# A change to a kernel

A Trainium2 kernel in raw Bass. Each change is traced through the code before it is run; then its result is given, and at the end why.

## The inputs

From the reference program:

~~~python
D_MODEL = 1024
BATCH = 1
SEQ = 1024
DEPTH = 1
MIX_WIDTH = D_MODEL
SB_HEADS = 8
SB_HEAD_DIM = 64
SB_WIDTH = SB_HEADS * SB_HEAD_DIM
SB_SCALE = SB_HEAD_DIM ** -0.5
MLA_HEADS = 4
QK_NOPE = 128
QK_ROPE = 64
V_DIM = 128
Q_LORA = 256
KV_LORA = 128
MLA_WIDTH = MLA_HEADS * V_DIM
MLA_SCALE = (QK_NOPE + QK_ROPE) ** -0.5
ROPE_BASE = 10000.0
IN_COLS = 3 * SB_WIDTH + Q_LORA + KV_LORA + QK_ROPE
D_FF = 4 * D_MODEL
BLOCK_Q = 128
NORM_EPS = 1e-6
_first_inputs = first_inputs
_narrow_inputs = first_inputs
DEPTH_2 = 2
BLOCK = 128
HEAD_DIM = 64
N_HEADS_FOX = 16
N_HEADS_DIL = 16
WIDTH_FOX = N_HEADS_FOX * HEAD_DIM
WIDTH_DIL = N_HEADS_DIL * HEAD_DIM
DIL_PATTERNS = ((128, 1), (512, 4), (2048, 16))
N_HEADS_RET = 4
RET_QK_DIM = 256
RET_V_DIM = 512
RET_CHUNK = 128
ROT_BASE = 10000.0
EPS = 1e-6
NEG = -1e30
N_EVEN = (DEPTH_2 + 1) // 2
N_ODD = DEPTH_2 // 2
EVEN_IN = 4 * WIDTH_FOX + N_HEADS_FOX + 4 * WIDTH_DIL
EVEN_MIX = WIDTH_FOX + WIDTH_DIL
f32 = jnp.float32
def setup_inputs(seed=0):
    out = dict(first_inputs(seed))
    for name, value in second_inputs(seed + 1).items():
        if name != "x":
            out[name + "_2"] = value
    return out
def setup_inputs(seed=0):
    import zlib
    import numpy as np
    out = dict(_drawn_inputs(seed))
    spreads = {}
    factors = {'even_norm_2': 8.0, 'even_b_f_2': 3.947, 'odd_norm_2': 64.0, 'final_norm_2': 7.38}
    for name, (base, spread) in spreads.items():
        noise = np.random.default_rng([zlib.crc32(name.encode()), seed]).standard_normal(out[name].shape)
        drawn = base * np.exp(spread * noise) if base else spread * noise
        out[name] = __import__('jax').numpy.asarray(drawn.astype(out[name].dtype))
    for name, factor in factors.items():
        out[name] = (out[name] * factor).astype(out[name].dtype)
    return out
~~~

## The kernel

This version passes the check below. Parts that the changes do not touch are left out, as marked.

~~~python
from contextlib import ExitStack
import numpy as np
import concourse.bass as bass
from concourse import mybir
ALU = mybir.AluOpType
ACT = mybir.ActivationFunctionType
F32 = mybir.dt.float32
FR = mybir.dt.float32r
BF16 = mybir.dt.bfloat16
I32 = mybir.dt.int32
P = 128
SEQ = 1024
D = 1024
KT = D // P
TT = SEQ // P
HALF = 512
EPS = 1e-6
NEG = -1e30
SB_HEADS, SB_DIM = 8, 64
SB_WIDTH = SB_HEADS * SB_DIM
MLA_HEADS, NOPE, ROPE, V_DIM = 4, 128, 64, 128
Q_LORA, KV_LORA = 256, 128
# ... lines 23 to 30 left out
RET_HEADS, RET_QK, RET_V = 4, 256, 512
# ... lines 32 to 39 left out
        self.sem = sem
        self.base = 0
    def at(self, v):
        return v + self.base
    def close(self, counts):
        self.base += counts
# ... lines 46 to 58 left out
    decay = np.where(late >= 0, gamma[:, None, None] ** np.maximum(late, 0)[None], 0.0) * RET_QK ** -0.5
    rf = np.zeros((P, 2), np.float32)
    i = r % (ROPE // 2)
    rf[:, 0] = (np.float32(10000.0) ** (-(i.astype(np.float32)) / np.float32(ROPE // 2))).astype(np.float32)
    rf[:, 1] = np.where(r % ROPE < ROPE // 2, -1.0, 1.0)
    return dict(causal=causal, dilated=dilated, ret_cos=np.cos(ang).astype(np.float32),
                ret_sin=np.sin(ang).astype(np.float32), decay=decay.astype(np.float32), rope=rf)
def program(nc, x, positions, attn_norm_g, w_in, q_a_norm_g, w_q_b, kv_a_norm_g, w_kv_b, sb_out_norm_g,
            mla_out_norm_g, w_o, mlp_norm_g, w_up, w_down, final_norm_g, even_norm, even_w_in, even_b_f,
            even_w_out, odd_norm, odd_w_in, odd_w_out, final_norm_2, out):
    top = ExitStack()
    def sem(name):
        return Mark(top.enter_context(nc.semaphore(name)))
    def allocator(ctx, stage):
        def sb(name, shape, dt=F32):
            return ctx.enter_context(nc.sbuf_tensor(f"{stage}_{name}", shape, dt))
        return sb
    sb0 = allocator(top, "all")
# ... lines 77 to 82 stand in the diff
    squares_dve = sem("squares_dve")
    mean_sq = sem("mean_sq")
    ln_done = sem("ln_done")
    root = sem("root")
    newton = sem("newton")
    normed = sem("normed")
    turned = sem("turned")
    hi_done = sem("hi_done")
    lo_done = sem("lo_done")
    w_raw = [sem(f"w_raw{i}") for i in range(5)]
    w_go = sem("w_go")
    w_hi = sem("w_hi")
    w_lo = sem("w_lo")
    w_used = sem("w_used")
    dense_done = sem("dense_done")
    dense_out = sem("dense_out")
    added = sem("added")
    doubled = sem("doubled")
# ... lines 101 to 143 left out
    H = nc.dram_tensor("scratch_h", [SEQ, D], F32).ap()
# ... lines 145 to 149 left out
    UH = sb0("u_hi", [P, KT, SEQ], FR)
    UL = sb0("u_lo", [P, KT, SEQ], FR)
    ident = sb0("ident", [P, P])
# ... lines 153 to 155 left out
    x2 = x.rearrange("b s d -> (b s) d")
    out2 = out.rearrange("b s d -> (b s) d")
    flat = lambda g: g.rearrange("a n -> (a n)")
    one = lambda g: g.rearrange("a k n -> (a k) n")
# ... lines 160 to 162 left out
    with nc.Block() as block:
        @block.scalar
        def _(act):
            load_exp_and_ln()
        @block.sync
        def _(sp):
            sp.sem_inc(stored.sem, 16)
        @block.vector
        def _(dve):
            for m in h_out:
                dve.sem_inc(m.sem, 16)
            dve.sem_inc(head_out.sem, 1)
            dve.sem_inc(y_out.sem, 1)
        @block.gpsimd
        def _(pool):
            nc.gpsimd.memset(ident[:], 0.0).then_inc(step_pool.sem, 1)
            nc.gpsimd.memset(mask_causal[:], 0.0).then_inc(step_pool.sem, 1)
            nc.gpsimd.memset(mask_strict[:], 0.0).then_inc(step_pool.sem, 1)
            pool.wait_ge(step_pool.sem, step_pool.at(3))
            nc.gpsimd.affine_select(out=ident[:], in_=ident[:], compare_op=ALU.not_equal, fill=1.0, base=0,
                                    pattern=[[-1, P]], channel_multiplier=1).then_inc(step_pool.sem, 1)
            nc.gpsimd.affine_select(out=mask_causal[:], in_=mask_causal[:], compare_op=ALU.is_ge, fill=NEG,
                                    base=0, pattern=[[-1, P]], channel_multiplier=1)
            nc.gpsimd.affine_select(out=mask_strict[:], in_=mask_strict[:], compare_op=ALU.is_gt, fill=NEG,
                                    base=0, pattern=[[-1, P]], channel_multiplier=1)
            pool.wait_ge(step_pool.sem, step_pool.at(4))
            nc.gpsimd.tensor_copy(ident16[:], ident[:]).then_inc(step_pool.sem, 1)
# ... lines 190 to 197 left out
        nc.scalar.activation(r, ln, ACT.Exp, scale=-0.5).then_inc(root.sem, 1)
# ... lines 199 to 214 left out
    def norm_stage(stage, segments, src=None, resident=None, dest=None, in_place=False, hi=None, lo=None, save=None,
                   ahead=None, opening=True, beside=None):
        ctx = ExitStack()
        sb = allocator(ctx, stage)
        ns = len(segments)
        W = sum(w for _, w, _ in segments)
        groups = [range(k, min(k + 4, W // P)) for k in range(0, W // P, 4)]
        ng = len(groups)
        xt = resident if src is None else sb("x", [P, TT, W])
        turning = hi is not None
        gains = sb("gains", [P, W])
        junk = sb("junk", [P, W])
        xn = sb("xn", [P, 2, W])
        stat = sb("stat", [P, 5, ns, TT])
        ss, v, ln, r, q = (stat[:, i] for i in range(5))
# ... lines 230 to 232 left out
        def place(t, g):
            return (slice(None), slice(groups[g][0], groups[g][-1] + 1), slice(t * P, t * P + P))
        block = nc.Block()
        with block:
            @block.sync
            def _(sp):
                for c0, w, g in segments:
                    sp.dma_start(gains[:, c0:c0 + w], g.partition_broadcast(P)).then_inc(gain_in.sem, 16)
                if src is not None:
                    rows = src.rearrange("(t p) d -> p t d", p=P)
                    for i in range(4):
                        sp.dma_start(xt[:, 2 * i:2 * i + 2, :], rows[:, 2 * i:2 * i + 2, :])\
                            .then_inc(tile_in[i].sem, 16)
                if ahead is not None:
                    w, per, unit = ahead
                    for u in range(w.slots):
                        w_load(sp, w, 0, per, u, unit(0, u))
                if save is not None:
                    sp.dma_start(save.rearrange("(t p) d -> p t d", p=P), xt[:]).then_inc(stored.sem, 16)
                    sp.wait_ge(stored.sem, stored.at(16))
                if dest is not None:
                    to = dest.rearrange("(t p) d -> p t d", p=P)
                    for t in range(TT):
                        sp.wait_ge(normed.sem, normed.at(t + 1))
# ... lines 257 to 260 left out
            def _(pool):
                if ahead is not None:
                    w, per, unit = ahead
                    w_open_pool(pool, w)
                    for u in range(w.slots):
                        w_split(pool, w, 0, per, u, fresh=True)
                if beside is not None:
                    beside(pool)
            @block.scalar
            def _(act):
                for t in range(0, TT, 2):
                    if src is not None:
                        act.wait_ge(tile_in[t // 2].sem, tile_in[t // 2].at(16))
                    if t:
                        act.wait_ge(squares.sem, squares.at(t // 2 * ns))
                    for s, (c0, w, g) in enumerate(segments):
                        nc.scalar.activation(junk[:, c0:c0 + w], xt[:, t, c0:c0 + w], ACT.Square,
                                             accum_out=ss[:, s, t:t + 1]).then_inc(squares.sem, 1)
                rstd_chain_act(act, v, ln, r)
                if turning:
                    for t in range(TT):
                        for g in range(ng):
                            n = ng * t + g
                            act.wait_ge(turned.sem, turned.at(n + 1))
                            nc.scalar.activation(hi[place(t, g)], banks(n), ACT.Copy).then_inc(hi_done.sem, 1)
            @block.vector
            def _(dve):
                for t in range(1, TT, 2):
                    if src is not None:
                        dve.wait_ge(tile_in[t // 2].sem, tile_in[t // 2].at(16))
                    if t > 1:
                        dve.wait_ge(squares_dve.sem, squares_dve.at(t // 2 * ns))
                    for s, (c0, w, g) in enumerate(segments):
                        nc.vector.tensor_tensor_reduce(out=xn[:, 0, c0:c0 + w], in0=xt[:, t, c0:c0 + w],
                                                       in1=xt[:, t, c0:c0 + w], scale=1.0, scalar=0.0, op0=ALU.mult,
                                                       op1=ALU.add, accum_out=ss[:, s, t:t + 1])\
                            .then_inc(squares_dve.sem, 1)
                dve.wait_ge(squares.sem, squares.at(TT // 2 * ns))
                dve.wait_ge(squares_dve.sem, squares_dve.at(TT // 2 * ns))
                for s, (c0, w, g) in enumerate(segments):
                    last = nc.vector.tensor_scalar(v[:, s, :], ss[:, s, :], 1.0 / w, EPS, ALU.mult, ALU.add)
                last.then_inc(mean_sq.sem, 1)
                rstd_chain_dve(dve, v, r, q)
                dve.wait_ge(gain_in.sem, gain_in.at(16 * ns))
                def scale(t):
                    if dest is not None and t >= 2:
                        dve.wait_ge(h_out[t % 2].sem, h_out[t % 2].at(16 * (t // 2 + 1)))
                    for s, (c0, w, g) in enumerate(segments):
                        last = nc.vector.scalar_tensor_tensor(
                            out=xt[:, t, c0:c0 + w] if in_place else xn[:, t % 2, c0:c0 + w], in0=xt[:, t, c0:c0 + w],
                            scalar=r[:, s, t:t + 1], in1=gains[:, c0:c0 + w],
                            op0=ALU.mult, op1=ALU.mult)
                    last.then_inc(normed.sem, 1)
                if src is not None:
                    for i in range(4):
                        dve.wait_ge(tile_in[i].sem, tile_in[i].at(16))
                scale(0)
                scale(1)
                for t in range(TT):
                    if turning:
                        for g in range(ng):
                            n = ng * t + g
                            dve.wait_ge(hi_done.sem, hi_done.at(n + 1))
                            nc.vector.tensor_tensor(lo[place(t, g)], banks(n), hi[place(t, g)].bitcast(F32),
                                                    ALU.subtract).then_inc(lo_done.sem, 1)
                    if t + 2 < TT:
                        scale(t + 2)
            @block.tensor
            def _(pe):
                if ahead is not None:
                    w_open_pe(pe, ahead[0], opening)
                if turning:
                    for t in range(TT):
                        pe.wait_ge(normed.sem, normed.at(t + 1))
                        for g in range(ng):
                            n = ng * t + g
                            if n >= 4:
                                pe.wait_ge(lo_done.sem, lo_done.at(n - 3))
                            for c, k in enumerate(groups[g]):
                                last = nc.tensor.transpose(ps[:, n % 4, c * P:c * P + P],
                                                           xn[:, t % 2, k * P:k * P + P], ident[:])
                            last.then_inc(turned.sem, 1)
        gain_in.close(16 * ns)
        if src is not None:
            for m in tile_in:
                m.close(16)
        if save is not None:
            stored.close(16)
        squares.close(TT // 2 * ns)
        squares_dve.close(TT // 2 * ns)
        rstd_close()
        normed.close(TT)
        if turning:
            turned.close(ng * TT)
            hi_done.close(ng * TT)
            lo_done.close(ng * TT)
# ... lines 357 to 362 stand in the diff
            self.parts = parts
        def __getitem__(self, at):
            rows, s, columns = at
            return self.parts[s][rows, columns]
    class Weights:
        def __init__(self, sb, slots, base=None):
            old = base.slots if base else 0
            self.slots = slots
            raw = sb("w_raw", [P, slots - old, SEQ])
            hi = sb("w_hi", [P, slots - old, SEQ], FR)
            lo = sb("w_lo", [P, slots - old, SEQ], FR)
            self.raw, self.hi, self.lo = (Slots((parts.parts if base else []) + [t[:, s, :] for s in range(slots - old)])
                                          for parts, t in zip((base.raw, base.hi, base.lo) if base else (0, 0, 0),
                                                              (raw, hi, lo)))
    def w_load(sp, w, it, per, u, parts):
        sp.wait_ge(w_lo.sem, w_lo.at(it * per + u + 1))
        for dst, src in parts(w.raw[:, u % w.slots, :]):
            sp.dma_start(dst, src).then_inc(w_raw[u % w.slots].sem, 16)
    def w_open_pool(pool, w):
        pool.sem_inc(w_lo.sem, w.slots)
    def w_open_pe(pe, w, opening=True):
        pe.sem_inc(w_used.sem, w.slots - (1 if opening else 0))
    def w_split(pool, w, it, per, u, loads=1, fresh=False):
        s = u % w.slots
        uses = per // w.slots
        pool.wait_ge(w_raw[s].sem, w_raw[s].at((it * uses + u // w.slots + 1) * 16 * loads))
        if not fresh:
            pool.wait_ge(w_used.sem, w_used.at(it * per + u + 1))
        pool.sem_inc(w_go.sem, 1)
        nc.gpsimd.tensor_copy(w.hi[:, s, :], w.raw[:, s, :]).then_inc(w_hi.sem, 1)
        pool.wait_ge(w_hi.sem, w_hi.at(it * per + u + 1))
        nc.gpsimd.tensor_tensor(w.lo[:, s, :], w.raw[:, s, :], w.hi[:, s, :].bitcast(F32),
                                ALU.subtract).then_inc(w_lo.sem, 1)
    def w_arrived(pe, w, it, per, u):
        pe.wait_ge(w_lo.sem, w_lo.at(it * per + u + 1 + w.slots))
    def w_close(w, rounds, per, opening=True):
        w_lo.close(rounds * per + w.slots)
        w_used.close(rounds * per + w.slots - (1 if opening else 0))
# ... lines 401 to 403 left out
    def w_load_all(sp, w, rounds, per, unit, ahead):
        if not ahead:
            with sp.Fori(0, rounds) as it:
                for u in range(per):
                    w_load(sp, w, it, per, u, unit(it, u))
# ... lines 409 to 427 left out
    def product(dst, lhs, rhs, first, last, opens=False):
# ... lines 429 to 447 left out
    def pair_unit(weight, bases):
        return lambda it, u: cols(weight, it * P + bases[u])
    def out_unit(weight):
        rows = weight.rearrange("(k p) n -> p k n", p=P)
        return lambda it, u: lambda raw: [(raw.rearrange("p (k c) -> p k c", c=HALF),
                                           rows[:, 2 * u:2 * u + 2, bass.ds(it * HALF, HALF)])]
    def mlp_unit(up, down):
        drows = down.rearrange("(k p) n -> p k n", p=P)
        n = HALF // P
        def unit(it, u):
            if u < n:
                return cols(up, it * HALF + u * P)
            half, pair = divmod(u - n, 2)
            return lambda raw: [(raw.rearrange("p (k c) -> p k c", c=HALF),
                                 drows[:, bass.ds(it * n + 2 * pair, 2), half * HALF:(half + 1) * HALF])]
        return unit
    def ret_unit(weight):
        rows = weight.rearrange("(k p) n -> p k n", p=P)
        qk_w, v_w = RET_HEADS * RET_QK, RET_HEADS * RET_V
        def unit(it, u):
            if u < 4:
                a, base = u % 2, qk_w * (u // 2)
                return lambda raw: [(raw.rearrange("p (k c) -> p k c", c=RET_QK),
                                     rows[:, 4 * a:4 * a + 4, bass.ds(it * RET_QK + base, RET_QK)])]
            return cols(weight, it * RET_V + (2 * qk_w + (u - 4) * P if u < 8 else 2 * qk_w + v_w + (u - 8) * P))
        return unit
    def stick_stage(stage, rounds, weight, bases, w):
        ctx = ExitStack()
        sb = allocator(ctx, stage)
        per = 3
        ND = 2 * per
        KN, QN, VN = (sb(name, [P, SEQ]) for name in ("k_next", "q_next", "v_next"))
        NEXT = (KN, QN, VN)
        QHL, KHH, KLO = (sb(name, [P, 2, SEQ], FR) for name in ("q_hi_lo", "k_hi_hi", "k_lo"))
        V = sb("v", [P, 2, TT, P])
# ... lines 483 to 535 left out
        block = nc.Block()
        with block:
            @block.sync
            def _(sp):
                for p in range(1, rounds):
                    for u in range(per):
                        w_load(sp, w, p, per, u, cols(weight, p * P + bases[u]))
# ... lines 543 to 677 left out
            def _(act):
                def take_half(p, n, src):
# ... lines 680 to 688 left out
                    nc.scalar.activation(NEXT[u][:, half * HALF:(half + 1) * HALF], src, ACT.Copy,
                                         scale=SB_DIM ** -0.5 if u == 1 else 1.0).then_inc(dense_out.sem, 1)
# ... lines 691 to 842 left out
    def even_stage(stage, kinds, rounds, weight, bases, b_f, w, after):
        ctx = ExitStack()
        sb = allocator(ctx, stage)
        per = 4
        total = rounds * len(kinds)
        starts = [i * rounds for i in range(len(kinds))]
        QN, KN, VN, GN = (sb(name, [P, SEQ]) for name in ("q_next", "k_next", "v_next", "g_next"))
        NEXT = (QN, KN, VN, GN)
        QHL, KHH, KLO = (sb(name, [P, 2, SEQ], FR) for name in ("q_hi_lo", "k_hi_hi", "k_lo"))
        GT, GE = sb("gT", [P, SEQ]), sb("ge", [P, SEQ])
        NS = 16
        GROUPS = 4
# ... lines 855 to 869 left out
        stat = sb("stat", [P, 4, NS])
# ... lines 871 to 915 left out
        block = nc.Block()
        with block:
            @block.sync
            def _(sp):
                for dst, src in cols(weight, 4 * WIDTH)(f_raw):
                    sp.dma_start(dst, src).then_inc(w_raw[4].sem, 16)
                sp.dma_start(fb[:], b_f).then_inc(table_in.sem, 16)
                for u in range(w.slots, per):
                    w_load(sp, w, 0, per, u, cols(weight, bases[0][u]))
                for i, (start, cs) in enumerate(zip(starts, bases)):
                    with sp.Fori(0 if i else 1, rounds) as it:
                        for u in range(per):
                            w_load(sp, w, it + start if start else it, per, u, cols(weight, it * P + cs[u]))
                sp.wait_ge(w_lo.sem, w_lo.at(total * per + w.slots))
                for u in range(w.slots):
                    for dst, src in after(0, u)(w.raw[:, u, :]):
                        sp.dma_start(dst, src).then_inc(w_raw[u].sem, 16)
# ... lines 933 to 1005 left out
            def _(pe):
# ... lines 1007 to 1107 left out
                def forget():
                    pe.wait_ge(forget_w.sem, forget_w.at(2))
                    hi, lo = (f.rearrange("p b c -> p (b c)") for f in (f_hi, f_lo))
# ... lines 1111 to 1133 left out
            def _(act):
                act.dma_start(dilated[:], tables["dilated"]).then_inc(gain_in.sem, 16)
                def take_half(pair, n, bank):
                    u, half = n // 2, n % 2
                    act.wait_ge(dense_done.sem, dense_done.at(ND * pair + n + 1))
                    nc.scalar.activation(NEXT[u][:, half * HALF:(half + 1) * HALF], ps[:, bank, :], ACT.Copy,
                                         scale=SB_DIM ** -0.5 if u == 0 else 1.0).then_inc(dense_out.sem, 1)
# ... lines 1141 to 1150 left out
                def split_of(pair, hh, i):
                    src, dst = ((QN, QHL), (KN, KHH), (KN, KHH))[i]
                    out_rows = main(1 - hh) if i == 2 else main(hh)
                    nc.scalar.activation(dst[out_rows, hh, :], src[main(hh), :], ACT.Copy).then_inc(split_hi.sem, 1)
                def v_hi(pair, g, bank):
# ... lines 1156 to 1158 left out
                    rows = bank.rearrange("p (t c) -> p t c", c=P)
# ... lines 1160 to 1283 left out
            def _(dve):
# ... lines 1285 to 1303 left out
                def v_lo(pair, g, bank):
                    dve.wait_ge(v_out_act.sem, v_out_act.at(2 * pair + g + 1))
                    rows = bank.rearrange("p (t c) -> p t c", c=P)
# ... lines 1307 to 1436 left out
    def low_stage(stage, weight, C, KR, RC, RS, kept, load_after):
        ctx = ExitStack()
        sb = allocator(ctx, stage)
        w = Weights(sb, 5, kept)
        c0 = 3 * SB_WIDTH
# ... lines 1442 to 1460 left out
        block = nc.Block()
        with block:
            @block.sync
            def _(sp):
                sp.dma_start(pos[:], positions.rearrange("b s -> (b s)").partition_broadcast(P))\
                    .then_inc(step_pos.sem, 16)
                sp.dma_start(rf[:], tables["rope"]).then_inc(step_pos.sem, 16)
                for u in range(5):
                    w_load(sp, w, 0, 5, u, units[u])
                load_after(sp)
                sp.wait_ge(table_in.sem, table_in.at(32))
            @block.gpsimd
            def _(pool):
                w_open_pool(pool, w)
                for u in range(5):
                    w_split(pool, w, 0, 5, u, loads[u])
# ... lines 1477 to 1495 left out
            def _(act):
                act.wait_ge(step_dve.sem, step_dve.at(9))
                nc.scalar.activation(RS[:], A[:], ACT.Sin).then_inc(step_act.sem, 1)
                act.wait_ge(step_dve.sem, step_dve.at(18))
                nc.scalar.activation(RC[:], B[:], ACT.Sin).then_inc(step_act.sem, 1)
                for n in range(6):
                    u, half = n // 2, n % 2
                    act.wait_ge(dense_done.sem, dense_done.at(n + 1))
                    nc.scalar.activation(CT[:, u, half * HALF:half * HALF + HALF], ps[:, n % 6, :], ACT.Copy)\
                        .then_inc(dense_out.sem, 1)
                for t in range(TT):
                    act.wait_ge(turned.sem, turned.at(t + 1))
                    nc.scalar.activation(C[:, t, :], ps[:, 6 + t % 2, 0:3 * P], ACT.Copy).then_inc(hi_done.sem, 1)
                load_exp_and_ln()
# ... lines 1510 to 1568 left out
    def latent_weights(raw, WH, WL, XH, XL):
# ... lines 1570 to 1575 left out
        def split(pool):
# ... lines 1577 to 1579 left out
            for i, (W_, X_) in enumerate(((WH, XH), (WL, XL))):
                pool.wait_ge(step_pool.sem, step_pool.at(1 + i))
                for it in range(2):
                    for k in range(2):
                        v = W_[:, k * QW:(k + 1) * QW].rearrange("p (h c) -> p h c", c=NOPE + ROPE)
                        src = v[:, 2 * it:2 * it + 2, NOPE:NOPE + ROPE]
# ... lines 1586 to 1621 left out
        block = nc.Block()
# ... lines 1623 to 1699 left out
    def latent_stage(stage, QN, KN, QRP, KRH, KRL, V, rows, x, g_sb):
        ctx = ExitStack()
        sb = allocator(ctx, stage)
# ... lines 1703 to 1706 left out
        stat = sb("stat", [P, 4, MLA_HEADS * TT])
        top_, nb, tot, inv = (stat[:, i, :] for i in range(4))
        W = SB_WIDTH
        gains = sb("gains", [P, W])
        junk, xn = sb("junk", [P, W]), sb("xn", [P, 2, W])
        sums = sb("sums", [P, 5, TT])
        ss, v, ln, r, q = (sums[:, i, :] for i in range(5))
# ... lines 1714 to 1752 left out
        block = nc.Block()
        with block:
            @block.sync
            def _(sp):
                sp.dma_start(bias[:], tables["causal"]).then_inc(table_in.sem, 16)
                sp.dma_start(gains[:], g_sb.partition_broadcast(P)).then_inc(gain_in.sem, 16)
                of = OM.rearrange("(t p) d -> p t d", p=P)
                for i in range(4):
                    sp.dma_start(x[:, 2 * i:2 * i + 2, :], of[:, 2 * i:2 * i + 2, 0:W]).then_inc(tile_in[i].sem, 16)
# ... lines 1762 to 1866 left out
            def _(dve):
                def bounded(long, c):
# ... lines 1869 to 1873 left out
                    nc.vector.tensor_tensor_reduce(
                        out=probs_of(long, c), in0=scores_of(long)[:, 0:n], in1=bias[:, (TT - 1 - qt) * P:SEQ],
                        scale=1.0, scalar=-3e38, op0=ALU.add, op1=ALU.max, accum_out=top_[:, s])\
# ... lines 1877 to 1901 left out
                def scale(t):
# ... lines 1903 to 1906 left out
                def lo_of(t):
                    dve.wait_ge(hi_done.sem, hi_done.at(t + 1))
                    at = (slice(None), slice(0, W // P), slice(t * P, t * P + P))
                    nc.vector.tensor_tensor(UL[at], TURN.rearrange("p (k c) -> p k c", c=P), UH[at].bitcast(F32),
                                            ALU.subtract).then_inc(lo_done.sem, 1)
# ... lines 1912 to 1960 left out
    def out_stage(stage, ktiles, weight, residual, X, from_dram, w, ahead):
        ctx = ExitStack()
        sb = allocator(ctx, stage)
        per = ktiles // 2
# ... lines 1965 to 1971 left out
        block = nc.Block()
        with block:
            @block.sync
            def _(sp):
                w_load_all(sp, w, 2, per, out_unit(weight), ahead)
            @block.gpsimd
            def _(pool):
                w_split_all(pool, w, 2, per, ahead)
# ... lines 1980 to 2016 left out
            def _(dve):
                dve.sem_inc(added.sem, TT)
                if from_dram:
                    for k in range(ktiles):
                        dve.wait_ge(hi_done.sem, hi_done.at(k + 1))
                        nc.vector.tensor_tensor(y(k)[1], yraw[:, k % 2, :], y(k)[0].bitcast(F32), ALU.subtract)\
                            .then_inc(lo_done.sem, 1)
                with dve.Fori(0, 2) as it:
                    for t in range(TT):
                        dve.wait_ge(dense_done.sem, dense_done.at(TT * it + t + 1))
                        dve.wait_ge(tile_in[t // 2].sem, tile_in[t // 2].at(16))
                        x_at = X[:, t, bass.ds(it * HALF, HALF)]
                        nc.vector.tensor_tensor(x_at, ps[:, t, :], x_at, ALU.add).then_inc(added.sem, 1)
# ... lines 2030 to 2040 left out
    def mlp_stage(stage, up, down, h, w):
        ctx = ExitStack()
        sb = allocator(ctx, stage)
        GT_ = 4
        rounds = D_FF // (GT_ * P)
        per = 2 * GT_
        XH = sb("hid_hi", [P, GT_, SEQ], FR)
        XL = sb("hid_lo", [P, GT_, SEQ], FR)
        A = sb("relu", [P, 2, HALF])
        B = sb("square", [P, 2, HALF])
        block = nc.Block()
        with block:
            @block.sync
            def _(sp):
                w_load_all(sp, w, rounds, per, mlp_unit(up, down), True)
            @block.gpsimd
            def _(pool):
                w_split_all(pool, w, rounds, per, True)
# ... lines 2059 to 2089 left out
            def _(act):
                with act.Fori(0, rounds) as it:
                    for n in range(8):
                        act.wait_ge(dense_done.sem, dense_done.at(8 * it + n + 1))
                        nc.scalar.activation(A[:, n % 2, :], ps[:, n % 4, :], ACT.Relu).then_inc(relu_done.sem, 1)
                        act.wait_ge(relu_done.sem, relu_done.at(8 * it + n + 1))
                        if n >= 2:
                            act.wait_ge(lo_done.sem, lo_done.at(8 * it + n - 1))
                        nc.scalar.activation(B[:, n % 2, :], A[:, n % 2, :], ACT.Square).then_inc(square_done.sem, 1)
# ... lines 2099 to 2122 left out
    def retention_stage(stage, weight, w):
        ctx = ExitStack()
        sb = allocator(ctx, stage)
        per = 12
# ... lines 2127 to 2133 left out
        V = sb("v", [P, TT, RET_V])
# ... lines 2135 to 2141 left out
        stat = sb("stat", [P, TT, 12])
        S = [ps[:, 0:2, :].rearrange("p b c -> p (b c)"), ps[:, 2:4, :].rearrange("p b c -> p (b c)")]
        block = nc.Block()
        with block:
            @block.sync
            def _(sp):
                sp.dma_start(COS[:], tables["ret_cos"]).then_inc(gain_in.sem, 16)
                sp.dma_start(SIN[:], tables["ret_sin"]).then_inc(gain_in.sem, 16)
                w_load_all(sp, w, RET_HEADS, per, ret_unit(weight), True)
            @block.gpsimd
            def _(pool):
                w_split_all(pool, w, RET_HEADS, per, True)
# ... lines 2154 to 2242 left out
            def _(act):
                with act.Fori(0, RET_HEADS) as it:
# ... lines 2245 to 2277 left out
                    act.dma_start(YT[bass.ds(it * NV, NV), :, :].rearrange("a p t -> p a t"), yT[:])\
                        .then_inc(stored.sem, 16)
                act.wait_ge(stored.sem, stored.at(16 * RET_HEADS))
            @block.vector
            def _(dve):
                dve.wait_ge(gain_in.sem, gain_in.at(32))
                with dve.Fori(0, RET_HEADS) as it:
                    for i, dst in enumerate((Q, K)):
                        for half in range(2):
# ... lines 2287 to 2294 left out
                            nc.vector.tensor_tensor(tmp[:, 0, :], odd, SIN[:, at], ALU.mult).then_inc(rot_step.sem, 1)
                            nc.vector.tensor_tensor(dst[:, 1, at], even, SIN[:, at], ALU.mult)\
                                .then_inc(rot_step.sem, 1)
                            nc.vector.tensor_tensor(tmp[:, 1, :], odd, COS[:, at], ALU.mult).then_inc(rot_step.sem, 1)
# ... lines 2299 to 2310 left out
                    def gate(j):
                        c = NV * it + j
                        dve.wait_ge(gate_exp.sem, gate_exp.at(4 * c + 3))
                        nc.vector.scalar_tensor_tensor(out=GE[:], in0=GT[:, j, :], scalar=0.0, in1=GE[:], op0=ALU.min,
                                                       op1=ALU.subtract).then_inc(gate_step.sem, 1)
# ... lines 2316 to 2324 left out
                    dve.wait_ge(table_in.sem, table_in.at(16 * it + 16))
# ... lines 2326 to 2330 left out
                    def gated_out(i):
                        at = slice(i * P, i * P + P)
                        dve.wait_ge(y_turned.sem, y_turned.at(TT * it + i + 1))
                        nc.vector.tensor_tensor(yT[:, :, at], ps[:, 4 + i % 2, :].rearrange("p (v c) -> p v c", c=P),
                                                GT[:, :, at], ALU.mult).then_inc(y_out.sem, 1)
# ... lines 2336 to 2338 left out
                    dve.wait_ge(stored.sem, stored.at(16 * it))
                    for i in range(TT):
# ... lines 2341 to 2349 left out
                        nc.vector.tensor_scalar(st[:, 8:9], st[:, 7:8], EPS, None, ALU.add).then_inc(stats_done.sem, 1)
# ... lines 2351 to 2353 left out
                        dve.wait_ge(root.sem, root.at(c + 1))
                        nc.vector.tensor_tensor(q, r, r, ALU.mult).then_inc(newton.sem, 1)
                        dve.wait_ge(newton.sem, newton.at(4 * c + 1))
                        nc.vector.tensor_tensor(q, q, v, ALU.mult).then_inc(newton.sem, 1)
                        dve.wait_ge(newton.sem, newton.at(4 * c + 2))
                        nc.vector.tensor_scalar(q, q, -0.5, 1.5, ALU.mult, ALU.add).then_inc(newton.sem, 1)
                        dve.wait_ge(newton.sem, newton.at(4 * c + 3))
                        nc.vector.tensor_tensor(r, r, q, ALU.mult).then_inc(newton.sem, 1)
                        dve.wait_ge(newton.sem, newton.at(4 * c + 4))
                        if i >= 2:
                            dve.wait_ge(y_turned.sem, y_turned.at(TT * it + i - 1))
                        nc.vector.tensor_scalar(YN[:, i % 2, :], o, st[:, 6:7], r, ALU.subtract, ALU.mult)\
                            .then_inc(normed.sem, 1)
# ... lines 2367 to 2371 left out
        gain_in.close(32)
        table_in.close(16 * R_)
        dense_done.close(24 * R_)
        dense_out.close(16 * R_)
        rot_step.close(24 * R_)
        v_turned.close(8 * R_)
        v_out_dve.close(8 * R_)
        gate_exp.close(4 * NV * R_)
        gate_step.close(2 * NV * R_)
        for m in (scores_ready, decayed, pv_done, ln_done, root, normed, y_turned, y_out):
            m.close(TT * R_)
        stats_done.close(3 * TT * R_)
        newton.close(4 * TT * R_)
        stored.close(16 * R_)
        ctx.close()
    def weights_for(stage, slots, base=None):
        ctx = ExitStack()
        return ctx, Weights(allocator(ctx, stage), slots, base)
# ... lines 2390 to 2396 stand in the diff
    kept, w = weights_for("kept", 2)
    residual = ExitStack()
    X = residual.enter_context(nc.sbuf_tensor("residual_1", [P, TT, D], F32))
    C = X[:, 0:3, :].rearrange("p a b -> p (a b)").rearrange("p (t c) -> p t c", t=TT)
    RC, RS, QR, TR = (X[:, i, :] for i in range(3, 7))
    raw = X[:, 5:8, :].rearrange("p a b -> p (a b)")[:, 0:LATENT_COLS]
    WH, WL = (U[:, 0:3, :].rearrange("p a b -> p (a b)")[:, 0:LATENT_COLS] for U in (UH, UL))
    XH, XL = (U[:, 3, :].rearrange("p (i j k c) -> p i j k c", i=2, j=2, k=2) for U in (UH, UL))
    QRP = UH[:, KT // 2:, :]
    KRH, KRL = UL[:, 4, :], UL[:, 5, :]
    mla = ExitStack()
    sbm = allocator(mla, "latent0")
    KR = sbm("k_rope", [P, SEQ])
    load_raw, split_raw = latent_weights(raw, WH, WL, XH, XL)
    low_stage("low", one(w_in), C, KR, RC, RS, w, load_raw)
    QN = sbm("qn", [P, MLA_HEADS, SEQ])
# ... lines 2413 to 2441 stand in the diff
        out_stage("wr", 2 * PAIRS, one(odd_w_out), H, X, True, w, False)
        norm_stage("nz", [(0, D, final_norm_2)], resident=X, dest=out2)
    kept.close()
    top.close()
_INS = ["x", "positions", "attn_norm_g", "w_in", "q_a_norm_g", "w_q_b", "kv_a_norm_g", "w_kv_b", "sb_out_norm_g",
        "mla_out_norm_g", "w_o", "mlp_norm_g", "w_up", "w_down", "final_norm_g", "even_norm_2", "even_w_in_2",
        "even_b_f_2", "even_w_out_2", "odd_norm_2", "odd_w_in_2", "odd_w_out_2", "final_norm_2"]
def kernel(**inputs):
    import numpy as _np
    import concourse.bacc as _bacc
    from concourse import mybir as _mybir
    from concourse.bass_utils import run_bass_kernel_spmd as _run
    nc = _bacc.Bacc("TRN2", target_bir_lowering=False, num_devices=1)
    arrays, args = {}, []
    for name in _INS:
        a = _np.ascontiguousarray(inputs[name])
        arrays[f"in_{name}_dram"] = a
        args.append(nc.dram_tensor(f"in_{name}_dram", a.shape, _mybir.dt.from_np(a.dtype), kind="ExternalInput").ap())
    args.append(nc.dram_tensor("out_0_dram", (1, SEQ, D), F32, kind="ExternalOutput").ap())
# ... lines 2461 to 2463 left out
~~~

## The check

Each version is built for the chip and then run in the instruction-level simulator with its race detector on. The run must end, and the outputs must be finite and agree with the reference within bounds. A version can fail by a data race, a semaphore race, a deadlock, NaN or inf, wrong values, a read of memory that it has not written, or a refusal by the build. The simulator fills memory that was never written with NaN and refuses most reads of bytes that still belong to an earlier tile. The race detector takes semaphore waits and drains, with what follows from them, as order. Queue order serves between TensorE's matmuls and transposes, except in the row-tile case below; on another engine it does not order a compute instruction's write after an earlier compute instruction's read, whatever the distance. It also counts as data races, when nothing orders them, two engines on one PSUM bank and 32-partition quadrant, reads included; two matmuls from different row tiles of one tiling mode into one bank and quadrant; and two Pool instructions in which different Q7 cores both read or both write the same 16 partitions, the cores being counted from each operand's start partition. A wait on an engine's compute instruction covers its earlier compute instructions. Most reads of SBUF or PSUM bytes last written under another tensor's name are refused, padding included.

## Change 1, to the kernel above

~~~diff
--- before.py
+++ after.py
@@ -77,6 +77,9 @@
     ps = top.enter_context(nc.psum_tensor("ps", [P, 8, HALF], F32))
     tile_in = [sem(f"tile_in{i}") for i in range(4)]
     gain_in = sem("gain_in")
+    gain_turned = sem("gain_turned")
+    gain_out = sem("gain_out")
+    rescaled = sem("rescaled")
     table_in = sem("table_in")
     stored = sem("stored")
     squares = sem("squares")
@@ -357,6 +360,234 @@
         if dest is not None:
             for m in h_out:
                 m.close(16 * (TT // 2))
+        ctx.close()
+    def turn_norm_stage(stage, segments, hi, lo, src=None, resident=None, save=None, ahead=None, opening=True,
+                        beside=None, diagonal=None, pre=None):
+        ctx = ExitStack()
+        sb = allocator(ctx, stage)
+        ns = len(segments)
+        W = sum(w for _, w, _ in segments)
+        NK = W // P
+        GROUPS = (range(0, TT // 2), range(TT // 2, TT))
+        GT_ = TT // 2
+        xt = resident if src is None else sb("x", [P, TT, W])
+        gain_rows = sb("gain_rows", [NK, P])
+        gains = sb("gains", [P, NK])
+        junk = sb("junk", [P, W])
+        junk_dve = sb("junk_dve", [P, W])
+        phases = 1 if pre is None else 2
+        stat = sb("stat", [P, 2 * phases, 5, ns, GT_])
+        scaled = sb("scaled", [P, TT, ns, P]) if diagonal is None else diagonal
+        pre_gains = None if pre is None else sb("pre_gains", [P, W])
+        LAST = 2 * (phases - 1)
+        def group_stat(j):
+            return (stat[:, j, i] for i in range(5))
+        def segment_of(k):
+            return next(s for s, (c0, w, g) in enumerate(segments) if c0 <= k * P < c0 + w)
+        def bank(n):
+            return ps[:, n % 8, :]
+        def place(n):
+            g, k = divmod(n, NK)
+            return (slice(None), k, slice(g * HALF, g * HALF + HALF))
+        block = nc.Block()
+        with block:
+            @block.sync
+            def _(sp):
+                for c0, w, g in segments:
+                    sp.dma_start(gain_rows[c0 // P:(c0 + w) // P, :], g.rearrange("(k p) -> k p", p=P))\
+                        .then_inc(gain_in.sem, 16)
+                if pre is not None:
+                    sp.dma_start(pre_gains[:], pre.partition_broadcast(P)).then_inc(table_in.sem, 16)
+                if src is not None:
+                    rows = src.rearrange("(t p) d -> p t d", p=P)
+                    for i in range(4):
+                        sp.dma_start(xt[:, 2 * i:2 * i + 2, :], rows[:, 2 * i:2 * i + 2, :])\
+                            .then_inc(tile_in[i].sem, 16)
+                if ahead is not None:
+                    w, per, unit = ahead
+                    for u in range(w.slots):
+                        w_load(sp, w, 0, per, u, unit(0, u))
+                if save is not None:
+                    if pre is not None:
+                        sp.wait_ge(rescaled.sem, rescaled.at(TT))
+                    sp.dma_start(save.rearrange("(t p) d -> p t d", p=P), xt[:]).then_inc(stored.sem, 16)
+                    sp.wait_ge(stored.sem, stored.at(16))
+            @block.gpsimd
+            def _(pool):
+                if ahead is not None:
+                    w, per, unit = ahead
+                    w_open_pool(pool, w)
+                    pool.wait_ge(mean_sq.sem, mean_sq.at(LAST + 2))
+                    for u in range(w.slots):
+                        w_split(pool, w, 0, per, u, fresh=True)
+                if beside is not None:
+                    beside(pool)
+            @block.scalar
+            def _(act):
+                def squared(g):
+                    ss, v, ln, r, q = group_stat(g)
+                    for i in (0, 2):
+                        t = GROUPS[g][i]
+                        if src is not None:
+                            act.wait_ge(tile_in[t // 2].sem, tile_in[t // 2].at(16))
+                        if t:
+                            act.wait_ge(squares.sem, squares.at(t // 2 * ns))
+                        for s, (c0, w, _) in enumerate(segments):
+                            nc.scalar.activation(junk[:, c0:c0 + w], xt[:, t, c0:c0 + w], ACT.Square,
+                                                 accum_out=ss[:, s, i:i + 1]).then_inc(squares.sem, 1)
+                def chain(j):
+                    ss, v, ln, r, q = group_stat(j)
+                    act.wait_ge(mean_sq.sem, mean_sq.at(j + 1))
+                    nc.scalar.activation(ln, v, ACT.Ln).then_inc(ln_done.sem, 1)
+                    act.wait_ge(ln_done.sem, ln_done.at(j + 1))
+                    nc.scalar.activation(r, ln, ACT.Exp, scale=-0.5).then_inc(root.sem, 1)
+                def squared_again(t):
+                    ss, v, ln, r, q = group_stat(2 + t // GT_)
+                    act.wait_ge(rescaled.sem, rescaled.at(t + 1))
+                    act.wait_ge(squares.sem, squares.at(TT // 2 * ns + t))
+                    nc.scalar.activation(junk[:], xt[:, t, :], ACT.Square, accum_out=ss[:, 0, t % GT_:t % GT_ + 1])\
+                        .then_inc(squares.sem, 1)
+                squared(0)
+                chain(0)
+                act.wait_ge(gain_turned.sem, gain_turned.at(1))
+                nc.scalar.activation(gains[:], bank(7)[:, 0:NK], ACT.Copy).then_inc(gain_out.sem, 1)
+                squared(1)
+                act.wait_ge(gain_out.sem, gain_out.at(1))
+                if pre is not None:
+                    chain(1)
+                    for t in range(GT_):
+                        squared_again(t)
+                    chain(2)
+                    squared_again(4)
+                    squared_again(5)
+                for n in range(2 * NK):
+                    if n == 1:
+                        if pre is not None:
+                            squared_again(6)
+                            squared_again(7)
+                        chain(LAST + 1)
+                    act.wait_ge(turned.sem, turned.at(n + 1))
+                    nc.scalar.activation(hi[place(n)], bank(n), ACT.Copy, scale=gains[:, n % NK:n % NK + 1])\
+                        .then_inc(hi_done.sem, 1)
+            @block.vector
+            def _(dve):
+                def squared(g):
+                    ss, v, ln, r, q = group_stat(g)
+                    for i in (1, 3):
+                        t = GROUPS[g][i]
+                        if src is not None:
+                            dve.wait_ge(tile_in[t // 2].sem, tile_in[t // 2].at(16))
+                        if t > 1:
+                            dve.wait_ge(squares_dve.sem, squares_dve.at(t // 2 * ns))
+                        for s, (c0, w, _) in enumerate(segments):
+                            nc.vector.tensor_tensor_reduce(out=junk_dve[:, c0:c0 + w], in0=xt[:, t, c0:c0 + w],
+                                                           in1=xt[:, t, c0:c0 + w], scale=1.0, scalar=0.0,
+                                                           op0=ALU.mult, op1=ALU.add, accum_out=ss[:, s, i:i + 1])\
+                                .then_inc(squares_dve.sem, 1)
+                    dve.wait_ge(squares.sem, squares.at((g + 1) * 2 * ns))
+                    dve.wait_ge(squares_dve.sem, squares_dve.at((g + 1) * 2 * ns))
+                    mean(g)
+                def mean(j):
+                    ss, v, ln, r, q = group_stat(j)
+                    for s, (c0, w, _) in enumerate(segments):
+                        last = nc.vector.tensor_scalar(v[:, s, :], ss[:, s, :], 1.0 / w, EPS, ALU.mult, ALU.add)
+                    last.then_inc(mean_sq.sem, 1)
+                def mean_again(g):
+                    dve.wait_ge(squares.sem, squares.at(TT // 2 * ns + (g + 1) * GT_))
+                    mean(2 + g)
+                def chain(j):
+                    ss, v, ln, r, q = group_stat(j)
+                    dve.wait_ge(root.sem, root.at(j + 1))
+                    dve.wait_ge(mean_sq.sem, mean_sq.at(j + 1))
+                    nc.vector.tensor_tensor(q, r, r, ALU.mult).then_inc(newton.sem, 1)
+                    dve.wait_ge(newton.sem, newton.at(4 * j + 1))
+                    nc.vector.tensor_tensor(q, q, v, ALU.mult).then_inc(newton.sem, 1)
+                    dve.wait_ge(newton.sem, newton.at(4 * j + 2))
+                    nc.vector.tensor_scalar(q, q, -0.5, 1.5, ALU.mult, ALU.add).then_inc(newton.sem, 1)
+                    dve.wait_ge(newton.sem, newton.at(4 * j + 3))
+                    nc.vector.tensor_tensor(r, r, q, ALU.mult).then_inc(newton.sem, 1)
+                    dve.wait_ge(newton.sem, newton.at(4 * j + 4))
+                def diagonals(g):
+                    ss, v, ln, r, q = group_stat(LAST + g)
+                    for i, t in enumerate(GROUPS[g]):
+                        for s in range(ns):
+                            last = nc.vector.tensor_scalar(scaled[:, t, s, :], ident[:], r[:, s, i:i + 1], None,
+                                                           ALU.mult)
+                        last.then_inc(normed.sem, 1)
+                def rescale(t):
+                    ss, v, ln, r, q = group_stat(t // GT_)
+                    nc.vector.scalar_tensor_tensor(out=xt[:, t, :], in0=xt[:, t, :],
+                                                   scalar=r[:, 0, t % GT_:t % GT_ + 1], in1=pre_gains[:],
+                                                   op0=ALU.mult, op1=ALU.mult).then_inc(rescaled.sem, 1)
+                def lo_of(n):
+                    k = n % NK
+                    dve.wait_ge(hi_done.sem, hi_done.at(n + 1))
+                    nc.vector.scalar_tensor_tensor(out=lo[place(n)], in0=bank(n), scalar=gains[:, k:k + 1],
+                                                   in1=hi[place(n)].bitcast(F32), op0=ALU.mult, op1=ALU.subtract)\
+                        .then_inc(lo_done.sem, 1)
+                squared(0)
+                chain(0)
+                if pre is None:
+                    diagonals(0)
+                squared(1)
+                if pre is not None:
+                    dve.wait_ge(table_in.sem, table_in.at(16))
+                    for t in range(4):
+                        rescale(t)
+                    chain(1)
+                    rescale(4)
+                    mean_again(0)
+                    rescale(5)
+                    chain(2)
+                    diagonals(0)
+                    rescale(6)
+                    rescale(7)
+                dve.wait_ge(gain_out.sem, gain_out.at(1))
+                for n in range(2 * NK):
+                    if pre is not None and n == 1:
+                        mean_again(1)
+                    if n == min(3, NK - 1):
+                        chain(LAST + 1)
+                        diagonals(1)
+                    lo_of(n)
+            @block.tensor
+            def _(pe):
+                if ahead is not None:
+                    w_open_pe(pe, ahead[0], opening)
+                pe.wait_ge(gain_in.sem, gain_in.at(16 * ns))
+                nc.tensor.transpose(bank(7)[:, 0:NK], gain_rows[:], ident[0:NK, 0:NK]).then_inc(gain_turned.sem, 1)
+                pe.wait_ge(gain_out.sem, gain_out.at(1))
+                for n in range(2 * NK):
+                    g, k = divmod(n, NK)
+                    if n >= 8:
+                        pe.wait_ge(lo_done.sem, lo_done.at(n - 7))
+                    for i, t in enumerate(GROUPS[g]):
+                        if k == 0:
+                            if src is not None:
+                                pe.wait_ge(tile_in[t // 2].sem, tile_in[t // 2].at(16))
+                            pe.wait_ge(normed.sem, normed.at(t + 1))
+                        last = nc.tensor.matmul(bank(n)[:, i * P:i * P + P], xt[:, t, k * P:k * P + P],
+                                                scaled[:, t, segment_of(k), :], start=True, stop=True)
+                    last.then_inc(turned.sem, 1)
+        gain_in.close(16 * ns)
+        gain_turned.close(1)
+        gain_out.close(1)
+        if src is not None:
+            for m in tile_in:
+                m.close(16)
+        if save is not None:
+            stored.close(16)
+        squares.close(TT // 2 * ns + (TT if pre is not None else 0))
+        squares_dve.close(TT // 2 * ns)
+        if pre is not None:
+            table_in.close(16)
+            rescaled.close(TT)
+        for m in (mean_sq, ln_done, root):
+            m.close(2 * phases)
+        newton.close(8 * phases)
+        normed.close(TT)
+        for m in (turned, hi_done, lo_done):
+            m.close(2 * NK)
         ctx.close()
     class Slots:
         def __init__(self, parts):
@@ -2390,7 +2621,7 @@
     bases = [SB_WIDTH, 0, 2 * SB_WIDTH]
     even_bases = [[i * WIDTH for i in range(4)], [DIL_BASE + i * WIDTH for i in range(4)]]
     held, w = weights_for("sb", 3)
-    norm_stage("n1", [(0, D, flat(attn_norm_g))], src=x2, hi=UH, lo=UL, ahead=(w, 3, pair_unit(one(w_in), bases)),
+    turn_norm_stage("n1", [(0, D, flat(attn_norm_g))], src=x2, hi=UH, lo=UL, ahead=(w, 3, pair_unit(one(w_in), bases)),
                opening=False)
     stick_stage("sb", SB_HEADS // 2, one(w_in), bases, w)
     held.close()
@@ -2413,29 +2644,29 @@
     KN = sbm("kn", [P, MLA_HEADS, SEQ])
     V = sbm("v", [P, TT, MLA_HEADS * V_DIM])
     with nc.sbuf_tensor("c_hi", [P, 3, SEQ], FR) as CH, nc.sbuf_tensor("c_lo", [P, 3, SEQ], FR) as CL:
-        norm_stage("nc", [(0, Q_LORA, flat(q_a_norm_g)), (Q_LORA, KV_LORA, flat(kv_a_norm_g))], resident=C,
-                   hi=CH, lo=CL, beside=split_raw)
+        turn_norm_stage("nc", [(0, Q_LORA, flat(q_a_norm_g)), (Q_LORA, KV_LORA, flat(kv_a_norm_g))], resident=C,
+                   hi=CH, lo=CL, beside=split_raw,
+                        diagonal=V[:, :, 0:2 * P].rearrange("p t (s c) -> p t s c", c=P))
         step_pool.close(2)
         heads_stage("heads", CH, CL, WH, WL, XH, XL, KR, RC, RS, QR, TR[:, 0:HALF], QN, KN, QRP, KRH, KRL, V)
     latent_stage("mla", QN, KN, QRP, KRH, KRL, V, X[:, :, SB_WIDTH:], X[:, :, 0:SB_WIDTH], flat(sb_out_norm_g))
     mla.close()
     with residual:
-        norm_stage("no", [(0, SB_WIDTH, flat(mla_out_norm_g))], resident=X[:, :, SB_WIDTH:],
+        turn_norm_stage("no", [(0, SB_WIDTH, flat(mla_out_norm_g))], resident=X[:, :, SB_WIDTH:],
                    hi=UH[:, KT // 2:, :], lo=UL[:, KT // 2:, :], ahead=(w, KT // 2, out_unit(one(w_o))))
         out_stage("wo", KT, one(w_o), x2, X, False, w, True)
         held, w4 = weights_for("mlp", 4, w)
-        norm_stage("nm", [(0, D, flat(mlp_norm_g))], resident=X, hi=UH, lo=UL,
+        turn_norm_stage("nm", [(0, D, flat(mlp_norm_g))], resident=X, hi=UH, lo=UL,
                    ahead=(w4, 8, mlp_unit(one(w_up), one(w_down))))
         mlp_stage("mlp", one(w_up), one(w_down), X, w4)
         held.close()
-        norm_stage("nf", [(0, D, final_norm_g)], resident=X, in_place=True)
-        norm_stage("ne", [(0, D, flat(even_norm))], resident=X, hi=UH, lo=UL, save=H,
+        turn_norm_stage("ne", [(0, D, flat(even_norm))], resident=X, hi=UH, lo=UL, save=H, pre=final_norm_g,
                    ahead=(w, 4, pair_unit(one(even_w_in), even_bases[0])), opening=False)
     even_stage("even", ["fox", "dil"], PAIRS, one(even_w_in), even_bases, even_b_f.rearrange("a n -> n a"), w,
                out_unit(one(even_w_out)))
     with nc.sbuf_tensor("residual_2", [P, TT, D], F32) as X:
         out_stage("we", 2 * PAIRS, one(even_w_out), H, X, True, w, True)
-        norm_stage("nr", [(0, D, flat(odd_norm))], resident=X, hi=UH, lo=UL, save=H,
+        turn_norm_stage("nr", [(0, D, flat(odd_norm))], resident=X, hi=UH, lo=UL, save=H,
                    ahead=(w, 12, ret_unit(one(odd_w_in))))
     retention_stage("ret", one(odd_w_in), w)
     with nc.sbuf_tensor("residual_3", [P, TT, D], F32) as X:
~~~

### Trace

1. Hunks in order.
- Three semaphores are added: `gain_turned`, `gain_out`, `rescaled`.
- A new `turn_norm_stage` is added. It uses buffers `gain_rows` [NK,128], `gains` [128,NK], `junk`, `junk_dve`, `stat`, `scaled` and optional `pre_gains`, PSUM banks n % 8 with bank 7 also for the gains, and semaphores squares, squares_dve, mean_sq, ln_done, root, newton, normed, turned, hi_done, lo_done, gain_in, table_in, tile_in, stored.
- n1, nc, no, nm, ne and nr switch to it. nc places its diagonals in `V`. nf is removed and folded into ne through `pre=final_norm_g`. nz stays on `norm_stage`.

2. Gains. Each segment's DMA fills rows `c0 // P:(c0 + w) // P`: rows 0..7 for W=1024; rows 0:2 and 2:3 for nc. PE waits `gain_in` for 16*ns, so every row is in. The transpose takes [NK,128] with `ident[0:NK, 0:NK]` and gives [128,NK] fp32 in bank 7. ACT waits `gain_turned` 1, copies to `gains`, and increments `gain_out`. Can PE overwrite bank 7 too early, or collide there? `pe.wait_ge(gain_out.sem, gain_out.at(1))` precedes every matmul, so no. The transpose is a 3- or 8-row operand while later matmuls are full height, and the same wait separates them. ACT and DVE both wait for `gain_out` before using `gains` as a scalar.

3. Statistics, ns=1. ACT takes t=0,2 (columns 0,2 of group 0), DVE t=1,3 (columns 1,3). ACT waits squares 1, 2, 3 before t=2, 4, 6, which protects `junk`; DVE waits squares_dve 1, 2, 3 before t=3, 5, 7. `mean(0)` follows squares ≥2 and squares_dve ≥2, and `mean(1)` follows 4 and 4. All four columns are thus written before the read. With ns=2 the thresholds double, matching two increments per tile. Each semaphore has one incrementing engine.

4. Chains without `pre`. ACT chain(0) waits mean_sq 1 and posts ln_done 1, root 1. DVE chain(0) waits root 1 and newton 1..4, so r is complete. Chain(1) uses mean_sq 2, root 2, newton 5..8. Closes: 2*phases=2 and 8*phases=8, agreeing.

5. Is there a cycle in the ordering? NK=8: DVE issues diagonals(0), squared(1), then lo_of(0). ACT does squared(0), chain(0), gains, squared(1), hi 0, then chain(1) before hi 1; mean_sq 2 was posted before lo_of(0), so that is met. DVE does chain(1) and diagonals(1) before lo_of(3). PE at n=8 needs normed 5..8 and lo_done 1; both arrive. For NK=3, `min(3, NK - 1)` is 2, so diagonals(1) precede lo_of(2), while PE needs them at n=3. For NK=4 they precede lo_of(3), with PE needing them at n=4. It runs through.

6. PSUM banks. Matmul n puts four 128-column blocks into bank n%8, each with start=True and disjoint columns. The Trainium skill's PSUM page says the clear touches bits, not data, so earlier blocks survive. ACT reads after turned n+1, DVE after hi_done n+1. PE at n=8 waits lo_done 1, at n=15 lo_done 8, thus the previous DVE reader of that bank has finished, and with it ACT. No two engines share a bank at once.

7. Values. The output is xt[:, t, k].T times diag(r): feature rows by token columns, each scaled by its token's r. fp32 operands add only zeros. ACT multiplies by gains on partitions, the feature axis, and rounds to hi; DVE computes bank*gain − hi. `place(n)` covers columns g*512..g*512+511, matching tokens of the four tiles. For nc, `segment_of` gives 0,0,1. Correct mapping.

8. Operand rules. `lo_of` has one PSUM tensor input plus an SBUF tensor and SBUF scalar, all starting at partition 0, so neither the second-PSUM-input fault nor the quadrant hang applies. The skill's ScalarE page says scale may be a [128,1] pointer, which serves the Copy. The matmul's SBUF operands are both F32.

9. ne with `pre`, by hand. DVE: mean_sq 1, chain(0), squared(1) giving mean_sq 2, table_in 16, rescale 0..3 (rescaled 4), chain(1). ACT: chain(1) on mean_sq 2 gives root 2, squared_again 0..3 bring squares from 4 to 8. DVE: rescale(4), mean_again(0) waits squares 4+4=8, posts mean_sq 3; rescale(5). ACT chain(2) gives root 3, then squared_again 4, 5 wait rescaled 5, 6. DVE chain(2), diagonals(0), rescale 6, 7, then lo_of(0) waits hi_done 1. ACT hi 0 waits turned 1, which needs normed 4: present. At n=1 ACT does squared_again 6, 7 (squares 12), and DVE mean_again(1) waits 4+8=12, posting mean_sq 4; ACT chain(3) gives root 4 before hi 1. DVE chain(3) at n=3 waits newton 13..16. No cycle. Closes: squares 4+8=12, newton 16, mean_sq 4, rescaled 8, table_in 16.

10. Does `rescale` overwrite X under a reader? squared(1) made DVE wait squares 4 and squares_dve 4, so every first-phase read on both engines has ended. Later readers: ACT waits rescaled t+1; PE waits normed, incremented by a later DVE instruction, which covers earlier ones; the save DMA waits `rescaled.at(TT)`. Scalars: tiles 0..3 read r of group 0 after chain(0), tiles 4..7 after chain(1). This reproduces the removed nf, and H gets the rescaled residual as before.

11. Pool. `w_open_pool` increments w_lo before the mean_sq wait, so the loads on sync are not blocked. LAST+2 is 2 or 4, the last count the stage posts; that does not depend on Pool. In nc, `ahead` is None and `beside` starts at once as before.

12. `V` as diagonal: [P,8,512], columns 0:256 as [P,8,2,128]; all 16 blocks are written before PE reads. V is allocated before nc and is not C (X rows 0:3) nor raw (X rows 5:8). The heads stage's V writes are left out here; it is a separate block.

13. Space for ne: old 4096+4096+8192+160=16544 bytes; new 512+32+4096+4096+320+4096+4096=17248, up 704, in a stage without the wide MLP buffers. The other stages shrink or stay close.

14. Weighing: no fault has been found. The riskiest access is the in-place `rescale` of X, closed by the squares and squares_dve waits at the end of `squared(1)` and by `rescaled`/`normed` for later readers. A smaller doubt is left about builder treatment of the small transpose and pointer-scaled Copy. The forecast is a pass.

Verdict before the run: it passes the check (chance of passing: 88 in 100).

### Result

The version passed the check. It also gave the right result on a Trainium2 chip.

## Why change 1 passed

A near version deadlocked:

~~~text
DeadlockException: Deadlock detected!
simulate(): machine quiescent with 55 timeline(s) still parked — deadlock:
  core 0 I-11003: parked on SemWait { wait: SyncWait { sync_type: semaphore, id: 112, ant_name: Some("mean_sq"), wait_mode: sem_ge_imm, wait_value: Some(13), wait_reg: None }, receive_overhead_ns: 8 }
  core 0 I-11063: parked on SemWait { wait: SyncWait { sync_type: semaphore, id: 112, ant_name: Some("mean_sq"), wait_mode: sem_ge_imm, wait_value: Some(13), wait_reg: None }, receive_overhead_ns: 8 }
[cut]
~~~

From that version to this one:

~~~diff
--- before.py
+++ after.py
@@ -545,5 +545,5 @@
                 dve.wait_ge(gain_out.sem, gain_out.at(1))
                 for n in range(2 * NK):
-                    if pre is not None and n == 2:
+                    if pre is not None and n == 1:
                         mean_again(1)
                     if n == min(3, NK - 1):
~~~

The tightest place is the handshake in "ne" at n == 1. ACT there runs `squared_again(6)`, `squared_again(7)` and `chain(LAST + 1)`, which is chain(3) and waits `mean_sq.at(4)`, before it issues hi 1. DVE posts that fourth mean only in `mean_again(1)`. With `if pre is not None and n == 1:` DVE needs only hi_done 1 (for `lo_of(0)`) first, and ACT gives that at n = 0 before its chain. `mean_again(1)` then waits squares 4 + 8 = 12, which ACT posts before it waits.

The near version has `n == 2`. There DVE must finish `lo_of(1)` first, which waits hi_done 2. ACT gives hi_done 2 only after chain(3), and chain(3) needs the fourth mean: a cycle, by the code's own waits.

The message has two waiters on mean_sq at 13. They are likely ACT's `mean_sq.at(j + 1)` and Pool's `mean_sq.at(LAST + 2)`, both `at(4)`, which implies a base of 9. The message names neither engine, and DVE's parked wait on hi_done would be in the cut part.

The trace in hindsight. The forecast was right. Step 9 decided it: it places `squared_again(6)` and `squared_again(7)`, `mean_again(1)` and chain(3) before hi 1. Recounted, squares run 4, 8, 10, 12; mean_sq ends at 4 and newton at 16. Step 11's Pool wait of 4 also agrees, and step 13's 17248 against 16544 bytes adds up. Two details are false, without effect on the verdict. Step 2 calls the transpose a 3- or 8-row operand, but in "no" W is 512, so NK is 4 and it has 4 rows. Step 12 says that all 16 blocks are written before PE reads, but `diagonals(1)` comes after PE's first reads; each block is written before its own read, by the `normed.at(t + 1)` waits. The result settles step 14's doubt over the small transpose and the pointer-scaled Copy: both were built and ran, on the chip too. Step 12 rested partly on the left-out V writes of the heads stage.

To carry over. When statistics are interleaved with a per-tile ACT/DVE handshake, check at each loop index that the post one engine needs does not stand behind a wait on that engine's own next increment; a shift of one trip can close the cycle.
